# Per-map split of the softmax step, separate transpose and split-residual steps, and a rewritten step schedule in the differential-attention loop

A Trainium2 kernel in raw Bass, reviewed for correctness before it was run.

## The reference

~~~python
import math
import jax, jax.numpy as jnp
from jax import lax
import numpy as np
D_MODEL = 1024
BATCH = 1
SEQ = 1024
DEPTH = 1
CONV_WIDTH = D_MODEL // 2
CONV_K = 3
N_HEADS = 4
HEAD_DIM = D_MODEL // 16
V_DIM = 2 * HEAD_DIM
ATTN_WIDTH = N_HEADS * V_DIM
N_BRANCH = 2
D_FF = 4 * D_MODEL
Q_BLOCK = 128
EPS = 1e-6
IN_WIDTH = 3 * CONV_WIDTH + 3 * ATTN_WIDTH + N_BRANCH * D_MODEL
kernel_name = "hybrid_shortconv_diffattn_alibi_encoder"
def rmsnorm(x, g):
    xf = x.astype(jnp.float32)
    y = xf * lax.rsqrt(jnp.mean(xf * xf, axis=-1, keepdims=True) + EPS)
    return (y * g.astype(jnp.float32)).astype(x.dtype)
def alibi_slopes():
    i = jnp.arange(1, N_HEADS + 1, dtype=jnp.float32)
    return jnp.exp2(-8.0 * i / N_HEADS)
def diff_attention(q1, q2, k1, k2, v, lam):
    b, h, s, _ = q1.shape
    nb = s // Q_BLOCK
    scale = HEAD_DIM ** -0.5
    slopes = alibi_slopes()
    kpos = jnp.arange(s, dtype=jnp.float32)
    def to_blocks(q):
        return q.reshape(b, h, nb, Q_BLOCK, HEAD_DIM).transpose(2, 0, 1, 3, 4)
    starts = jnp.arange(nb, dtype=jnp.int32) * Q_BLOCK
    def block(args):
        q1b, q2b, start = args
        qpos = (start + jnp.arange(Q_BLOCK, dtype=jnp.int32)).astype(jnp.float32)
        bias = -slopes[:, None, None] * jnp.abs(qpos[:, None] - kpos[None, :])
        s1 = jnp.einsum('bhqd,bhkd->bhqk', q1b, k1).astype(jnp.float32) * scale + bias
        s2 = jnp.einsum('bhqd,bhkd->bhqk', q2b, k2).astype(jnp.float32) * scale + bias
        a = jax.nn.softmax(s1, axis=-1) - lam * jax.nn.softmax(s2, axis=-1)
        return jnp.einsum('bhqk,bhkv->bhqv', a.astype(v.dtype), v)
    o = lax.map(block, (to_blocks(q1), to_blocks(q2), starts))
    return o.transpose(1, 2, 0, 3, 4).reshape(b, h, s, V_DIM)
def mixing_block(u, w_in, b_gate, conv_w, w_conv_out, lambda_qk, subln_g,
                 w_attn_out, w_o, lam_init):
    b, s, _ = u.shape
    proj = u @ w_in
    cw, aw = CONV_WIDTH, ATTN_WIDTH
    offs = [cw, 2 * cw, 3 * cw, 3 * cw + aw, 3 * cw + 2 * aw, 3 * cw + 3 * aw]
    hc, bc, cc, q, k, v, gates = jnp.split(proj, offs, axis=-1)
    inner = cc * hc
    pad = jnp.pad(inner, ((0, 0), (CONV_K // 2, CONV_K // 2), (0, 0)))
    conv = pad[:, 0:s] * conv_w[0]
    for tap in range(1, CONV_K):
        conv = conv + pad[:, tap:tap + s] * conv_w[tap]
    y_conv = (bc * conv) @ w_conv_out
    q = q.reshape(b, s, N_HEADS, 2, HEAD_DIM)
    k = k.reshape(b, s, N_HEADS, 2, HEAD_DIM)
    q1 = q[:, :, :, 0].transpose(0, 2, 1, 3)
    q2 = q[:, :, :, 1].transpose(0, 2, 1, 3)
    k1 = k[:, :, :, 0].transpose(0, 2, 1, 3)
    k2 = k[:, :, :, 1].transpose(0, 2, 1, 3)
    vh = v.reshape(b, s, N_HEADS, V_DIM).transpose(0, 2, 1, 3)
    lq = lambda_qk.astype(jnp.float32)
    lam = (jnp.exp(jnp.sum(lq[0] * lq[1])) - jnp.exp(jnp.sum(lq[2] * lq[3]))
           + lam_init)
    o = diff_attention(q1, q2, k1, k2, vh, lam)
    o = rmsnorm(o, subln_g) * (1.0 - lam_init)
    o = o.transpose(0, 2, 1, 3).reshape(b, s, ATTN_WIDTH)
    y_attn = o @ w_attn_out
    g = jax.nn.sigmoid((gates + b_gate.reshape(-1)).astype(jnp.float32))
    g = g.reshape(b, s, N_BRANCH, D_MODEL)
    merged = (g[:, :, 0] * y_conv + g[:, :, 1] * y_attn).astype(u.dtype)
    return merged @ w_o
def setup_inputs(seed: int = 0) -> dict:
    key = jax.random.key(seed)
    ks = jax.random.split(key, 12)
    f32 = jnp.float32
    n = lambda k, shp: jax.random.normal(k, shp, dtype=f32)
    return {
        "x": n(ks[0], (BATCH, SEQ, D_MODEL)),
        "w_in": n(ks[1], (DEPTH, D_MODEL, IN_WIDTH)) * D_MODEL ** -0.5,
        "b_gate": 0.01 * n(ks[2], (DEPTH, N_BRANCH, D_MODEL)),
        "conv_w": n(ks[3], (DEPTH, CONV_K, CONV_WIDTH)) * CONV_K ** -0.5,
        "w_conv_out": n(ks[4], (DEPTH, CONV_WIDTH, D_MODEL)) * CONV_WIDTH ** -0.5,
        "lambda_qk": 0.1 * n(ks[5], (DEPTH, 4, HEAD_DIM)),
        "subln_g": 1.0 + 0.02 * n(ks[6], (DEPTH, V_DIM)),
        "w_attn_out": n(ks[7], (DEPTH, ATTN_WIDTH, D_MODEL)) * ATTN_WIDTH ** -0.5,
        "w_o": n(ks[8], (DEPTH, D_MODEL, D_MODEL)) * D_MODEL ** -0.5,
        "norm_g": 1.0 + 0.02 * n(ks[9], (DEPTH, 4, D_MODEL)),
        "w_ff1": n(ks[10], (DEPTH, D_MODEL, D_FF)) * D_MODEL ** -0.5,
        "w_ff2": n(ks[11], (DEPTH, D_FF, D_MODEL)) * D_FF ** -0.5,
    }
def reference(x, w_in, b_gate, conv_w, w_conv_out, lambda_qk, subln_g,
              w_attn_out, w_o, norm_g, w_ff1, w_ff2):
    h = x
    for l in range(DEPTH):
        lam_init = 0.8 - 0.6 * math.exp(-0.3 * l)
        u = rmsnorm(h, norm_g[l, 0])
        m = mixing_block(u, w_in[l], b_gate[l], conv_w[l], w_conv_out[l],
                         lambda_qk[l], subln_g[l], w_attn_out[l], w_o[l], lam_init)
        h = h + rmsnorm(m, norm_g[l, 1])
        u = rmsnorm(h, norm_g[l, 2])
        f = jnp.square(jax.nn.relu(u @ w_ff1[l])) @ w_ff2[l]
        h = h + rmsnorm(f, norm_g[l, 3])
    return h
_drawn_inputs = setup_inputs
def setup_inputs(seed=0):
    import zlib
    import numpy as np
    out = dict(_drawn_inputs(seed))
    spreads = {}
    factors = {'b_gate': 8.0, 'subln_g': 5.575}
    for name, (base, spread) in spreads.items():
        noise = np.random.default_rng([zlib.crc32(name.encode()), seed]).standard_normal(out[name].shape)
        drawn = base * np.exp(spread * noise) if base else spread * noise
        out[name] = __import__('jax').numpy.asarray(drawn.astype(out[name].dtype))
    for name, factor in factors.items():
        out[name] = (out[name] * factor).astype(out[name].dtype)
    return out
~~~

## The kernel before

This version passed the check below.

Parts that the change does not touch are left out, as marked.

~~~python
from contextlib import ExitStack
import concourse.bass as bass
from concourse import mybir
ALU = mybir.AluOpType
ACT = mybir.ActivationFunctionType
F32 = mybir.dt.float32
F32R = mybir.dt.float32r
P = 128
D = 1024
S = 1024
KT = D // P
TT = S // P
HALF = 512
NH = S // HALF
CONV_K = 3
CT = D // 2 // P
HEADS = 4
HD = D // 16
QB = S // P
FF = 4 * D
FFC = 4
CHUNKS = FF // P // FFC
EPS = 1e-6
LAM_INIT = 0.8 - 0.6
SCALE = HD ** -0.5
SLOPES = [2.0 ** (-8.0 * (h + 1) / HEADS) for h in range(HEADS)]
RING = 2
PAR_G = 0
PAR_B = PAR_G + 4 * KT
PAR_C = PAR_B + 2 * KT
PAR_S = PAR_C + CONV_K * CT
NPAR = PAR_S + 1
COL_H, COL_B, COL_C = 0, CT * P, 2 * CT * P
COL_Q = 3 * CT * P
COL_K = COL_Q + HEADS * P
COL_V = COL_K + HEADS * P
COL_G = COL_V + HEADS * P
TURN = [("q", 0), ("C", 7), ("q", 1), ("T", 7), ("k", 0), ("AV", 1), ("k", 1), ("v", 0), ("O", 1), ("v", 1),
        ("S", 0), ("h", 0), ("VT", 0), ("M", 0), ("h", 1), ("C", 0), ("S", 1), ("c", 0), ("T", 0), ("M", 1),
        ("c", 1), ("C", 1), ("S", 2), ("b", 0), ("T", 1), ("M", 2), ("b", 1), ("C", 2), ("S", 3), ("g", 0),
        ("T", 2), ("M", 3), ("g", 1), ("C", 3), ("S", 4), ("T", 3), ("M", 4), ("g", 2), ("C", 4), ("AV", 0), ("S", 5),
        ("T", 4), ("M", 5), ("g", 3), ("C", 5), ("O", 0), ("S", 6), ("T", 5), ("M", 6), ("C", 6), ("S", 7), ("T", 6),
        ("M", 7)]
FROM_LAST_HEAD = [("C", 7), ("T", 7), ("AV", 1), ("O", 1)]
FIRST_TURN = [x for x in TURN if x not in FROM_LAST_HEAD]
AFTER = [[("g", 0), ("C", 7), ("g", 1), ("T", 7), ("g", 2), ("AV", 1), ("ZS", 0), ("ZS", 1), ("g", 3), ("O", 1)],
         [("ZS", 2), ("ZS", 3), ("g", 0), ("OS", 0), ("OS", 1), ("g", 1), ("OS", 2), ("OS", 3), ("g", 2), ("g", 3)]]
PANELS = ["q", "k", "v", "h", "c", "b", "g"]
GATE_PANELS = 2
HEAD_PANELS = len(PANELS) - 1 + GATE_PANELS
HEAD_UNITS = 2 * HEAD_PANELS
GATE_TURNS = 2 * KT // GATE_PANELS
TB = {x: n for n, x in enumerate([x for x in FIRST_TURN if x[0] in ("VT", "T", "AV", "O")]
                                 + [x for x in FROM_LAST_HEAD if x[0] != "C"])}
TB_USES = len(TB)
PASSES = ((0, 0), (0, 1), (1, 0))
def unit_of(i, kind, n, after=False):
    if after:
        return i * (2 * GATE_PANELS) + (2 * HEADS * (len(PANELS) - 1) + n)
    return i * HEAD_UNITS + (2 * PANELS.index(kind) + n)
def panel_of(i, kind, n, after=False, ahead=0):
    per, first = (GATE_PANELS, HEADS * (len(PANELS) - 1)) if after else (HEAD_PANELS, PANELS.index(kind))
    j = first + n // 2 + ahead
    return i * per + j, j % RING, i * (per // RING) + j // RING
def tb_use(i, kind, n):
    return (i - ((kind, n) in FROM_LAST_HEAD)) * TB_USES + TB[kind, n]
def one(ap, i):
    return ap[:, bass.ds(i, 1)].rearrange("p o c -> p (o c)")
def build(nc, x, w_in, b_gate, conv_w, w_conv_out, lambda_qk, subln_g, w_attn_out, w_o, norm_g,
          w_ff1, w_ff2, out):
    ctx = ExitStack()
    def sb(name, shape, dt=F32, scope=None):
        return (scope or ctx).enter_context(nc.sbuf_tensor(name, shape, dt))
    def sem(name):
        return ctx.enter_context(nc.semaphore(name))
    with ctx:
        act_hl = [sb("act_hi", [P, KT, S], F32R), sb("act_lo", [P, KT, S], F32R)]
        w_raw = [sb(f"w_raw{s}", [P, KT, P]) for s in range(RING)]
        w_hl = [[sb(f"w_hi{s}", [P, KT, P], F32R), sb(f"w_lo{s}", [P, KT, P], F32R)] for s in range(RING)]
        ident = sb("ident", [P, P])
        ones = sb("ones", [P, P])
# ... lines 82 to 88 left out
        sub_gain = par[:, NPAR + 1:NPAR + 2]
        neg_max, exp_sum, recip = small[:, 0:2], small[:, 2:4], small[:, 4:6]
        weight2, eps, spare, maxima = small[:, 6:7], small[:, 7:8], small[:, 8:9], small[:, 10:12]
        dots, dot_exp, lam_diff = small[:, 12:14], small[:, 14:16], small[:, 16:17]
        with ExitStack() as scope:
            z = sb("z", [P, CT, S], scope=scope)
            o = sb("o", [P, HEADS, S], scope=scope)
            with ExitStack() as loop_scope:
                table = sb("alibi", [P, 2 * S - P], scope=loop_scope)
                inner = sb("inner", [P, S + 2], scope=loop_scope)
                with ExitStack() as s1:
# ... lines 100 to 128 left out
        psum = ctx.enter_context(nc.psum_tensor("psum", [P, 8, HALF], F32))
        SB, TBK = 2, 6
        gates = nc.dram_tensor("gates_scratch", [2, KT, P, S], F32, kind="Internal").ap()
# ... lines 132 to 138 left out
        dot_exp_ready = sem("lambda_exp_ready")
        row_sums = [sem(f"row_sums{s}") for s in range(2)]
        row_dev = sem("row_deviations")
        row_rstd = sem("row_rstd")
        xn_ready = sem("x_normed")
        xt_done = sem("x_transposed")
        u_hi = sem("u_hi")
        u_ready = sem("u_ready")
        w_landed = [sem(f"w_landed{s}") for s in range(RING)]
        w_hi = sem("w_hi_ready")
        w_split = sem("w_split")
        proj_done = sem("proj_done")
        qk_hi = sem("qk_hi")
        qk_ready = sem("qk_ready")
        vt_ready = sem("vt_ready")
        h_ready = sem("h_ready")
        c_ready = sem("c_times_h_ready")
        taps = sem("conv_taps")
        z_ready = sem("z_ready")
        bias_ready = sem("gate_bias_ready")
        gate_ready = sem("gate_ready")
        gate_stored = [sem(f"gate_stored{s}") for s in range(2)]
        tb_done = sem("tb_done")
        tb_hi = sem("tb_hi")
        tb_free = sem("tb_free")
        s_done = sem("scores_done")
        s_read = sem("scores_read")
        table_ready = sem("alibi_scaled")
        max_ready = sem("max_ready")
        exp_done = sem("exp_done")
        combine = sem("combine_steps")
        a_ready = sem("a_ready")
        zhi_ready = sem("z_hi_ready")
        zlo_ready = sem("z_lo_ready")
        osq_ready = sem("o_squares_ready")
        odev_ready = sem("o_deviations_ready")
        o_scaled = sem("o_scaled")
        ohi_ready = sem("o_hi_ready")
        olo_ready = sem("o_lo_ready")
        gate_landed = [sem(f"gate_landed{s}") for s in range(2)]
        br_done = sem("branches_done")
        br_read = sem("branches_read")
        merge_steps = sem("merge_steps")
        merged_ready = sem("merged_ready")
        wo_done = sem("wo_done")
        m_ready = sem("m_ready")
        msq_ready = sem("m_squares_ready")
        msq_added = sem("m_squares_added")
        x2_landed = sem("x2_landed")
        msum_done = sem("m_sums_done")
        dev_ready = sem("deviations_ready")
        rstd_ready = sem("rstd_ready")
        res_done = sem("residual_transposed")
        m_scaled = sem("m_scaled")
        h_sum_ready = sem("residual_added")
# ... lines 194 to 213 left out
        P_BR = HEADS * (len(PANELS) - 1) + 2 * KT
        P_WO = P_BR + KT
        P_FF = P_WO + KT
        FF_PANELS = FFC + KT // 2
        P_END = P_FF + CHUNKS * FF_PANELS
        GATE_UNITS = 2 * GATE_PANELS
        FF1_UNITS, FF2_UNITS = NH * FFC, NH * KT
        FF_UNITS = FF1_UNITS + FF2_UNITS
# ... lines 222 to 225 left out
        def wait(eng, semaphore, value):
            if not isinstance(value, int) or value > 0:
                eng.wait_ge(semaphore, value)
        block = ctx.enter_context(nc.Block())
# ... lines 230 to 290 left out
        def _(pool):
# ... lines 292 to 303 left out
            with pool.Fori(0, KT) as i:
                for h in range(NH):
                    pool.wait_ge(msq_ready, i * NH + (h + 1))
                    pool.wait_ge(msq_added, i * NH + (h + NH - 1))
                    nc.gpsimd.tensor_tensor(ssq[h][:], ssq[h][:], fsq[h][:], ALU.add).then_inc(msq_added, 1)
            pool.wait_ge(res_done, NH * KT)
            nc.gpsimd.memset(acc[:], 0.0).then_inc(acc_done, FF2_UNITS)
        @block.tensor
        def _(pe):
# ... lines 313 to 323 left out
            def turn_x(h):
                pe.wait_ge(xn_ready, (h + 1) * (TT // NH))
                for kt in range(KT):
# ... lines 327 to 331 left out
                    mm.then_inc(xt_done, 1)
            def walk(i, steps, after=False):
                for kind, n in steps:
                    if kind in PANELS:
# ... lines 336 to 357 left out
                    elif kind == "S":
                        if n == 0:
                            pe.wait_ge(qk_ready, i * 4 + 4)
                        wait(pe, s_read, i * QB + n)
                        for c in range(2):
                            for half in range(NH):
                                nc.tensor.matmul(psum[:, SB + 2 * c + half], q_st[c][:, n * P:(n + 1) * P],
                                                 k_st[c][:, half_cols[half]], start=True, stop=False)
                        for half in range(NH):
                            for c in range(2):
                                mm = nc.tensor.matmul(psum[:, SB + 2 * c + half], q_st[c][own[c], n * P:(n + 1) * P],
                                                      k_lo[own[c], half_cols[half]], start=False, stop=True)
                        mm.then_inc(s_done, 1)
                    elif kind in ("VT", "T"):
                        if kind == "VT":
                            pe.wait_ge(vt_ready, i * 2 + 2)
                        else:
                            pe.wait_ge(a_ready, i * QB + (n + 1 if n < 7 else 0))
                        wait(pe, tb_free, tb_use(i, kind, n))
                        src = vt if kind == "VT" else e[0]
                        for k in range(TT):
                            mm = nc.tensor.transpose(psum[:, TBK + k // 4, (k % 4) * P:(k % 4 + 1) * P],
                                                     src[:, k * P:(k + 1) * P], ident[:])
                        mm.then_inc(tb_done, 1)
                    elif kind == "AV":
                        pe.wait_ge(tb_free, tb_use(i, kind, n))
                        product(psum[:, TBK], lambda a, kt: v_hl[a][:, kt], lambda b, kt: at_hl[b][:, kt],
                                range(TT)).then_inc(tb_done, 1)
                    elif kind == "O":
                        pe.wait_ge(osq_ready, i * 2 - n + 1)
                        pe.wait_ge(tb_free, tb_use(i, kind, n))
                        nc.tensor.matmul(psum[:, TBK], ones[:], dev[:], start=True, stop=True).then_inc(tb_done, 1)
            turn_x(0)
            pe.wait_ge(u_ready, KT)
# ... lines 392 to 397 left out
            walk(HEADS, AFTER[0], True)
            pe.wait_ge(s_read, HEADS * QB)
            pe.wait_ge(tb_free, HEADS * TB_USES)
            pe.sem_inc(br_read, 4)
# ... lines 402 to 445 left out
            with pe.Fori(0, CHUNKS) as i:
# ... lines 447 to 456 left out
                for j in range(KT // 2):
                    slot = (FFC + j) % RING
                    pe.wait_ge(w_split, i * FF_PANELS + (P_FF + FFC + j + 1))
                    for dd in range(2):
                        for h in range(NH):
# ... lines 462 to 464 left out
                            if u < 4:
                                pe.wait_ge(relu_done, i * FF1_UNITS + (FF1_UNITS - 3 + u))
                            else:
                                pe.wait_ge(acc_done, i * FF2_UNITS + (FF2_UNITS + u - 3))
                            product(psum[:, u % 4], lambda a, kt: w_hl[slot][a][:, 2 * kt + dd],
# ... lines 470 to 486 left out
        def _(act):
# ... lines 488 to 498 left out
            act.wait_ge(dots_ready, 2)
            nc.scalar.activation(dot_exp, dots, ACT.Exp).then_inc(dot_exp_ready, 1)
            act.wait_ge(vec_setup, 1)
            for h in range(NH):
                for t in range(4 * h, 4 * h + 4, 2):
                    act.wait_ge(x_landed[t], 16)
                    wait(act, row_sums[0], t // 2)
                    nc.scalar.activation(xsq[0][:], xn[:, t], ACT.Square, accum_out=stats[:, t:t + 1]
                                         ).then_inc(row_sums[0], 1)
                for s in range(2):
                    act.wait_ge(row_sums[s], 2 * h + 2)
                nc.scalar.activation(stats[:, TT + 4 * h:TT + 4 * h + 4], stats[:, 4 * h:4 * h + 4], ACT.Sqrt,
                                     bias=eps, scale=1.0 / D).then_inc(row_dev, 1)
                if h == 0:
                    split_hi(0, 0, 0)
                    act.wait_ge(par_ready, 1)
                for kt in range(KT):
                    n = h * KT + kt
                    act.wait_ge(xt_done, n + 1)
                    nc.scalar.activation(act_hl[0][:, kt, half_cols[h]], psum[:, SB + n % 4], ACT.Copy,
                                         scale=par[:, PAR_G + kt:PAR_G + kt + 1]).then_inc(u_hi, 1)
            nc.scalar.preload_act_table(ACT.Exp)
            def walk(i, steps, after=False):
                for kind, n in steps:
                    if kind in PANELS:
                        h = n % NH
                        if kind not in "cb" or h == 0:
                            act.wait_ge(proj_done, unit_of(i, kind, n, after) + 1)
                        if kind == "q":
                            for c in range(2):
                                ins = nc.scalar.activation(q_st[c][own[c], half_cols[h]], psum[own[c], h], ACT.Copy)
                            ins.then_inc(qk_hi, 1)
                        elif kind == "k":
                            for c in range(2):
                                for rows in (own[c], other[c]):
                                    ins = nc.scalar.activation(k_st[c][rows, half_cols[h]], psum[own[c], h], ACT.Copy)
                            ins.then_inc(qk_hi, 1)
                        elif kind == "v":
                            wait(act, a_ready, i * QB)
                            nc.scalar.activation(vt[:, half_cols[h]], psum[:, h], ACT.Copy).then_inc(vt_ready, 1)
                        elif kind == "h":
                            nc.scalar.activation(inner[:, 1 + h * HALF:1 + (h + 1) * HALF], psum[:, h], ACT.Copy
                                                 ).then_inc(h_ready, 1)
                        elif kind == "g":
                            if n == 0:
                                act.wait_ge(bias_ready, i + 1)
                            wait(act, gate_stored[h], i * (16 * GATE_PANELS) + 16 * (n // 2))
                            nc.scalar.activation(staging[h][:], psum[:, h], ACT.Tanh, scale=0.5,
                                                 bias=gate_bias[:, n // 2:n // 2 + 1]).then_inc(gate_ready, 1)
                            act.wait_ge(gate_ready, i * GATE_UNITS + (n + 1))
                            act.dma_start(one(gates.rearrange("b k p s -> p (b k) s"), i * GATE_PANELS + n // 2)
                                          [:, half_cols[h]], staging[h][:]).then_inc(gate_stored[h], 16)
                        if h == 0:
                            split_hi(*panel_of(i, kind, n, after, 1))
                    elif kind == "M":
                        act.wait_ge(max_ready, i * QB + (n + 1))
                        for c in range(2):
                            nc.scalar.activation(e[c][:], e[c][:], ACT.Exp, scale=SCALE, bias=neg_max[:, c:c + 1],
                                                 accum_out=exp_sum[:, c:c + 1]).then_inc(exp_done, 1)
                    elif kind in ("VT", "T"):
                        act.wait_ge(tb_done, tb_use(i, kind, n) + 1)
                        dst = v_hl[0][:] if kind == "VT" else at_hl[0][:, :, (n % 4) * P:(n % 4 + 1) * P]
                        nc.scalar.activation(dst, tb_tiles, ACT.Copy).then_inc(tb_hi, 1)
                    elif kind == "AV":
                        wait(act, o_scaled, i * 2 - n)
                        act.wait_ge(tb_done, tb_use(i, kind, n) + 1)
                        nc.scalar.activation(dev[:], psum[:, TBK], ACT.Square).then_inc(osq_ready, 1)
                    elif kind == "O":
                        act.wait_ge(tb_done, tb_use(i, kind, n) + 1)
                        nc.scalar.activation(dev[:], psum[:, TBK], ACT.Sqrt, bias=eps, scale=1.0 / (2 * HD)
                                             ).then_inc(odev_ready, 1)
                    elif kind == "ZS":
                        act.wait_ge(z_ready, NH * HEADS)
                        act.wait_ge(s_read, QB * HEADS)
                        nc.scalar.activation(z_hl[0][:, n], z[:, n], ACT.Copy).then_inc(zhi_ready, 1)
                    elif kind == "OS":
                        act.wait_ge(tb_free, HEADS * TB_USES)
                        act.wait_ge(o_scaled, 2 * n + 2)
                        nc.scalar.activation(o_hl[0][:, n], o[:, n], ACT.Copy).then_inc(ohi_ready, 1)
            walk(0, FIRST_TURN)
            with act.Fori(1, HEADS) as i:
                walk(i, TURN)
            for n, steps in enumerate(AFTER):
                walk(HEADS + n, steps, True)
            nc.scalar.preload_act_table(ACT.Tanh)
            with act.Fori(HEADS + len(AFTER), GATE_TURNS) as i:
                walk(i, [("g", n) for n in range(GATE_UNITS)], True)
            nc.scalar.preload_act_table(ACT.Sqrt)
# ... lines 587 to 600 left out
            for h in range(NH):
                act.wait_ge(msum_done, h + 1)
                wait(act, rstd_ready, 2 * h)
                nc.scalar.activation(dev[:], psum[:, 4], ACT.Sqrt, bias=eps, scale=1.0 / D).then_inc(dev_ready, 1)
                for kt in range(KT):
                    n = h * KT + kt
# ... lines 607 to 609 left out
                act.wait_ge(rstd_ready, 2 * h + 1)
                nc.scalar.activation(dev[:], psum[:, 5], ACT.Sqrt, bias=eps, scale=1.0 / D).then_inc(dev_ready, 1)
                for kt in range(KT):
                    n = h * KT + kt
# ... lines 614 to 616 left out
            def chunk(i, last):
                for j in range(FF_PANELS):
                    if j < FFC:
                        for h in range(NH):
# ... lines 621 to 628 left out
                            nc.scalar.activation(fsq[h][:], relu[h][:], ACT.Square).then_inc(fsq_ready, 1)
                    elif not (last and j == FF_PANELS - 1):
                        act.wait_ge(ff_done, i * FF_UNITS + (FF1_UNITS + 4 * (j - FFC) + 1))
                        split_hi(i * FF_PANELS + (P_FF + j + 1), (j + 1) % RING,
# ... lines 633 to 651 left out
        def _(dve):
            vec = nc.vector
            def lo_part(dst_hl, idx, src, semaphore, gain=None):
                hi, lo = dst_hl[0][idx].bitcast(F32), dst_hl[1][idx]
                if gain is None:
                    return vec.tensor_tensor(lo, src, hi, ALU.subtract).then_inc(semaphore, 1)
                return vec.scalar_tensor_tensor(out=lo, in0=src, scalar=gain, in1=hi, op0=ALU.mult,
                                                op1=ALU.subtract).then_inc(semaphore, 1)
# ... lines 660 to 665 left out
            for c in range(2):
                wait(dve, dots_ready, c)
                vec.tensor_tensor_reduce(out=lq_junk[:], in0=lqk[:, 2 * c], in1=lqk[:, 2 * c + 1], scale=1.0,
                                         scalar=0.0, op0=ALU.mult, op1=ALU.add, accum_out=dots[:, c:c + 1]
                                         ).then_inc(dots_ready, 1)
            dve.wait_ge(par_t, 1)
            vec.tensor_copy(par[:, 0:NPAR], psum[:, 7, 0:NPAR]).then_inc(par_ready, 1)
            dve.wait_ge(par_ready, 1)
            vec.tensor_scalar(sub_gain, par[:, PAR_S:NPAR], 1.0 - LAM_INIT, None, ALU.mult).then_inc(vec_setup, 1)
            dve.wait_ge(setup, 5)
            vec.scalar_tensor_tensor(out=table[:], in0=table[:], scalar=-1.0, in1=table[:], op0=ALU.mult,
                                     op1=ALU.min).then_inc(vec_setup, 1)
            dve.wait_ge(vec_setup, 3)
            vec.tensor_scalar(table[:], table[:], SLOPES[0] / SCALE, None, ALU.mult).then_inc(table_ready, 1)
            dve.wait_ge(dot_exp_ready, 1)
            vec.tensor_tensor(lam_diff, dot_exp[:, 1:2], dot_exp[:, 0:1], ALU.subtract).then_inc(vec_setup, 1)
            dve.wait_ge(vec_setup, 4)
            vec.tensor_scalar(neg_lam, lam_diff, -LAM_INIT, None, ALU.add).then_inc(vec_setup, 1)
            for h in range(NH):
                for t in range(4 * h + 1, 4 * h + 4, 2):
                    dve.wait_ge(x_landed[t], 16)
                    wait(dve, row_sums[1], t // 2)
                    vec.tensor_tensor_reduce(out=xsq[1][:], in0=xn[:, t], in1=xn[:, t], scale=1.0, scalar=0.0,
                                             op0=ALU.mult, op1=ALU.add, accum_out=stats[:, t:t + 1]
                                             ).then_inc(row_sums[1], 1)
                dve.wait_ge(row_dev, h + 1)
# ... lines 692 to 694 left out
                for t in range(4 * h, 4 * h + 4):
                    vec.tensor_scalar(xn[:, t], xn[:, t], stats[:, TT + t:TT + t + 1], None, ALU.mult
                                      ).then_inc(xn_ready, 1)
                if h == 0:
                    split_lo(0, 0)
                for kt in range(KT):
                    n = h * KT + kt
                    dve.wait_ge(u_hi, n + 1)
                    lo_part(act_hl, (slice(None), kt, half_cols[h]), psum[:, SB + n % 4], u_ready,
                            par[:, PAR_G + kt:PAR_G + kt + 1])
            def walk(i, steps, after=False):
                for kind, n in steps:
                    if kind in PANELS:
# ... lines 708 to 710 left out
                        if kind in "qk":
                            dve.wait_ge(qk_hi, i * 4 + (2 * "qk".index(kind) + h + 1))
                            for c in range(2):
                                hi = (q_st if kind == "q" else k_st)[c][own[c], cols].bitcast(F32)
                                lo = q_st[c][other[c], cols] if kind == "q" else k_lo[own[c], cols]
                                ins = vec.tensor_tensor(lo, psum[own[c], h], hi, ALU.subtract)
                            ins.then_inc(qk_ready, 1)
                        elif kind == "c":
                            dve.wait_ge(proj_done, u + 1)
                            dve.wait_ge(h_ready, i * 2 + (h + 1))
                            span = inner[:, 1 + h * HALF:1 + (h + 1) * HALF]
                            vec.tensor_tensor(span, psum[:, h], span, ALU.mult).then_inc(c_ready, 1)
                            if h == 1:
                                for tap in range(CONV_K):
                                    wc = par[:, bass.ds(i + (PAR_C + tap * CT), 1)]
                                    win = inner[:, tap:tap + S]
                                    if tap == 0:
                                        dve.wait_ge(c_ready, i * 2 + 2)
                                        vec.tensor_scalar(one(z, i), win, wc, None, ALU.mult).then_inc(taps, 1)
                                    else:
                                        dve.wait_ge(taps, i * CONV_K + tap)
                                        vec.scalar_tensor_tensor(out=one(z, i), in0=win, scalar=wc, in1=one(z, i),
                                                                 op0=ALU.mult, op1=ALU.add).then_inc(taps, 1)
                        elif kind == "b":
                            dve.wait_ge(proj_done, u + 1)
                            dve.wait_ge(taps, i * CONV_K + CONV_K)
                            vec.tensor_tensor(one(z, i)[:, cols], psum[:, h], one(z, i)[:, cols], ALU.mult
                                              ).then_inc(z_ready, 1)
                        if (kind, n) == (("g", 0) if after else ("c", 0)):
                            wait(dve, gate_ready, i * GATE_UNITS)
                            vec.tensor_scalar(gate_bias[:], par[:, bass.ds(i * GATE_PANELS + PAR_B, GATE_PANELS)], 0.5,
                                              None, ALU.mult).then_inc(bias_ready, 1)
                        if h == 0:
                            split_lo(*panel_of(i, kind, n, after, 1)[:2])
                    elif kind == "M":
                        if n == 0 and not isinstance(i, int):
                            vec.tensor_scalar(table[:], table[:], SLOPES[1] / SLOPES[0], None, ALU.mult
                                              ).then_inc(table_ready, 1)
                        if n == 0:
                            dve.wait_ge(table_ready, i + 1)
                        dve.wait_ge(s_done, i * QB + (n + 1))
                        vec.memset(spare, 0.0)
                        start = S - P - P * n
                        for c in range(2):
                            ins = vec.tensor_tensor_reduce(
                                out=e[c][:], in0=psum[:, SB + 2 * c:SB + 2 * c + 2].rearrange("p b c -> p (b c)"),
                                in1=table[:, start:start + S], scale=1.0, scalar=-3.0e38, op0=ALU.add, op1=ALU.max,
                                accum_out=maxima[:, c:c + 1])
                        ins.then_inc(s_read, 1)
                        dve.wait_ge(s_read, i * QB + (n + 1))
                        vec.tensor_scalar(neg_max, maxima, -SCALE, None, ALU.mult).then_inc(max_ready, 1)
                    elif kind == "C":
                        blk = i * QB + (n if n < 7 else -1)
                        dve.wait_ge(exp_done, blk * 2 + 2)
                        vec.reciprocal(recip, exp_sum).then_inc(combine, 1)
                        dve.wait_ge(combine, blk * 3 + 1)
                        vec.tensor_scalar(weight2, recip[:, 1:2], neg_lam, None, ALU.mult).then_inc(combine, 1)
                        dve.wait_ge(combine, blk * 3 + 2)
                        vec.tensor_scalar(e[1][:], e[1][:], weight2, None, ALU.mult).then_inc(combine, 1)
                        dve.wait_ge(combine, blk * 3 + 3)
                        vec.scalar_tensor_tensor(out=e[0][:], in0=e[0][:], scalar=recip[:, 0:1], in1=e[1][:],
                                                 op0=ALU.mult, op1=ALU.add).then_inc(a_ready, 1)
                    elif kind in ("VT", "T"):
                        dve.wait_ge(tb_hi, i * (QB + 1) + {"VT": 1, "T": 2 + n if n < 7 else 0}[kind])
                        if kind == "VT":
                            lo_part(v_hl, slice(None), tb_tiles, tb_free)
                        else:
                            lo_part(at_hl, (slice(None), slice(None), slice((n % 4) * P, (n % 4 + 1) * P)), tb_tiles,
                                    tb_free)
                    elif kind == "AV":
                        dve.wait_ge(osq_ready, i * 2 - n + 1)
                        vec.tensor_scalar(one(o, i - n)[:, half_cols[n]], psum[:, TBK], 1.0, None, ALU.mult
                                          ).then_inc(tb_free, 1)
                    elif kind == "O":
                        k = i * 2 - n
                        dve.wait_ge(odev_ready, k + 1)
                        vec.reciprocal(dev[:], dev[:]).then_inc(tb_free, 1)
                        dve.wait_ge(tb_free, tb_use(i, kind, n) + 1)
                        span = one(o, i - n)[:, half_cols[n]]
                        vec.scalar_tensor_tensor(out=span, in0=span, scalar=sub_gain, in1=dev[:], op0=ALU.mult,
                                                 op1=ALU.mult).then_inc(o_scaled, 1)
                    elif kind == "ZS":
                        dve.wait_ge(zhi_ready, n + 1)
                        lo_part(z_hl, (slice(None), n), z[:, n], zlo_ready)
                    elif kind == "OS":
                        dve.wait_ge(ohi_ready, n + 1)
                        lo_part(o_hl, (slice(None), n), o[:, n], olo_ready)
            walk(0, FIRST_TURN)
            with dve.Fori(1, HEADS) as i:
                walk(i, TURN)
            for n, steps in enumerate(AFTER):
                walk(HEADS + n, steps, True)
            with dve.Fori(HEADS + len(AFTER), GATE_TURNS) as i:
                walk(i, [("g", n) for n in range(GATE_UNITS)], True)
            with dve.Fori(0, KT // RING) as i:
                for j in range(RING):
                    for h in range(NH):
                        n = NH * j + h
                        for br in range(2):
# ... lines 810 to 812 left out
                            vec.scalar_tensor_tensor(out=prod[br][:], in0=gate_in[h][:, br], scalar=1.0,
                                                     in1=psum[:, 2 * h + br], op0=ALU.add, op1=ALU.mult
                                                     ).then_inc(br_read, 1)
                            if br == 0 and h == 0:
                                split_lo(i * RING + (P_BR + j + 1), (j + 1) % RING)
                        dve.wait_ge(br_read, i * (4 * RING) + (4 + 2 * n + 2))
                        vec.tensor_tensor(prod[2][:], prod[0][:], prod[1][:], ALU.add).then_inc(merge_steps, 1)
                        hi = one(act_hl[0], i * RING + j)[:, half_cols[h]]
                        lo = one(act_hl[1], i * RING + j)[:, half_cols[h]]
                        dve.wait_ge(merge_steps, i * (4 * RING) + (2 * n + 1))
                        vec.tensor_scalar(hi, prod[2][:], 0.5, None, ALU.mult).then_inc(merge_steps, 1)
                        dve.wait_ge(merge_steps, i * (4 * RING) + (2 * n + 2))
                        vec.scalar_tensor_tensor(out=lo, in0=prod[2][:], scalar=0.5, in1=hi.bitcast(F32),
                                                 op0=ALU.mult, op1=ALU.subtract).then_inc(merged_ready, 1)
            with dve.Fori(0, KT // RING) as i:
                for j in range(RING):
                    for h in range(NH):
                        dve.wait_ge(msq_ready, i * (RING * NH) + (NH * j + h + 1))
                        vec.tensor_scalar(one(m, i * RING + j)[:, half_cols[h]], psum[:, h], 1.0, None, ALU.mult
                                          ).then_inc(m_ready, 1)
                        if h == 0:
# ... lines 834 to 838 left out
            def scale_by(out_ap, in_ap, norm, kt, semaphore):
                col = PAR_G + norm * KT + kt
                vec.scalar_tensor_tensor(out=out_ap, in0=in_ap, scalar=par[:, col:col + 1], in1=rstd[:],
                                         op0=ALU.mult, op1=ALU.mult).then_inc(semaphore, 1)
            for h in range(NH):
                inverse(2 * h)
# ... lines 845 to 848 left out
                for kt in range(KT):
# ... lines 850 to 852 left out
                    dve.wait_ge(res_done, n + 1)
                    vec.tensor_tensor(span, psum[:, n % 4], span, ALU.add).then_inc(h_sum_ready, 1)
                inverse(2 * h + 1)
                dve.wait_ge(h_sum_ready, (h + 1) * KT)
# ... lines 857 to 864 left out
            def chunk(i, last):
                for j in range(FF_PANELS):
# ... lines 867 to 875 left out
                    else:
                        for dd in range(2):
                            for h in range(NH):
# ... lines 879 to 881 left out
                                span = acc[:, 2 * (j - FFC) + dd, half_cols[h]]
                                vec.tensor_tensor(span, psum[:, u % 4], span, ALU.add).then_inc(acc_done, 1)
                                if dd == 0 and h == 0 and not (last and j == FF_PANELS - 1):
                                    split_lo(i * FF_PANELS + (P_FF + j + 1), (j + 1) % RING)
# ... lines 886 to 889 left out
            for h in range(NH):
# ... lines 891 to 893 left out
                for kt in range(KT):
                    dve.wait_ge(y_scaled, h * KT + kt + 1)
                    vec.tensor_tensor(m[:, kt, half_cols[h]], m[:, kt, half_cols[h]], acc[:, kt, half_cols[h]],
                                      ALU.add).then_inc(y_ready, 1)
            for t in range(TT):
                dve.wait_ge(yt_done, t + 1)
                wait(dve, stored[t % 2], 16 * (t // 2))
                vec.tensor_copy(ost[t % 2][:, HALF:D], psum[:, 2 * (t % 2) + 1]).then_inc(ost_ready[t % 2], 1)
NAMES = ["x", "w_in", "b_gate", "conv_w", "w_conv_out", "lambda_qk", "subln_g", "w_attn_out", "w_o", "norm_g",
         "w_ff1", "w_ff2"]
def kernel(**inputs):
# ... lines 905 to 909 left out
    for name in NAMES:
        a = np.ascontiguousarray(inputs[name])
        arrays[f"in_{name}"] = a
        args.append(nc.dram_tensor(f"in_{name}", a.shape, mybir.dt.from_np(a.dtype), kind="ExternalInput").ap())
    args.append(nc.dram_tensor("out_0", (1, S, D), F32, kind="ExternalOutput").ap())
# ... lines 915 to 918 left out
~~~

## The change

The schedule is now written as short strings, and the score-reading step becomes two: `X` handles the second attention map and `M` the first, each with its own max, negated max and Exp. Vector's residual part of the transposed weights gets its own step, `TL`, so that it can sit behind the next block's score reads. With this, map 1 of block n+1 can be read and exponentiated while the tensor engine still transposes block n out of `e[0]`, and only `M` has to wait for that transpose. The steps after the last head are spread among the gate projections in the same way.

~~~diff
--- before.py
+++ after.py
@@ -34,25 +34,23 @@
 COL_Q = 3 * CT * P
 COL_K = COL_Q + HEADS * P
 COL_V = COL_K + HEADS * P
 COL_G = COL_V + HEADS * P
-TURN = [("q", 0), ("C", 7), ("q", 1), ("T", 7), ("k", 0), ("AV", 1), ("k", 1), ("v", 0), ("O", 1), ("v", 1),
-        ("S", 0), ("h", 0), ("VT", 0), ("M", 0), ("h", 1), ("C", 0), ("S", 1), ("c", 0), ("T", 0), ("M", 1),
-        ("c", 1), ("C", 1), ("S", 2), ("b", 0), ("T", 1), ("M", 2), ("b", 1), ("C", 2), ("S", 3), ("g", 0),
-        ("T", 2), ("M", 3), ("g", 1), ("C", 3), ("S", 4), ("T", 3), ("M", 4), ("g", 2), ("C", 4), ("AV", 0), ("S", 5),
-        ("T", 4), ("M", 5), ("g", 3), ("C", 5), ("O", 0), ("S", 6), ("T", 5), ("M", 6), ("C", 6), ("S", 7), ("T", 6),
-        ("M", 7)]
-FROM_LAST_HEAD = [("C", 7), ("T", 7), ("AV", 1), ("O", 1)]
+def steps(text):
+    return [(word[:-1], int(word[-1])) for word in text.split()]
+TURN = steps("C7 q0 q1 T7 TL7 k0 AV1 k1 v0 O1 v1 S0 h0 VT0 X0 M0 C0 h1 S1 X1 T0 M1 TL0 C1 c0 S2 X2 T1 M2 TL1 "
+             "C2 c1 S3 X3 b0 T2 M3 TL2 C3 b1 S4 X4 g0 T3 M4 TL3 C4 g1 AV0 S5 X5 T4 M5 TL4 C5 O0 g2 S6 X6 T5 M6 "
+             "TL5 C6 g3 S7 X7 T6 M7 TL6")
+FROM_LAST_HEAD = steps("C7 T7 TL7 AV1 O1")
 FIRST_TURN = [x for x in TURN if x not in FROM_LAST_HEAD]
-AFTER = [[("g", 0), ("C", 7), ("g", 1), ("T", 7), ("g", 2), ("AV", 1), ("ZS", 0), ("ZS", 1), ("g", 3), ("O", 1)],
-         [("ZS", 2), ("ZS", 3), ("g", 0), ("OS", 0), ("OS", 1), ("g", 1), ("OS", 2), ("OS", 3), ("g", 2), ("g", 3)]]
+AFTER = [steps("C7 g0 T7 TL7 g1 AV1 ZS0 ZS1 g2 O1 ZS2 g3"), steps("ZS3 OS0 g0 OS1 g1 OS2 g2 OS3 g3")]
 PANELS = ["q", "k", "v", "h", "c", "b", "g"]
 GATE_PANELS = 2
 HEAD_PANELS = len(PANELS) - 1 + GATE_PANELS
 HEAD_UNITS = 2 * HEAD_PANELS
 GATE_TURNS = 2 * KT // GATE_PANELS
 TB = {x: n for n, x in enumerate([x for x in FIRST_TURN if x[0] in ("VT", "T", "AV", "O")]
-                                 + [x for x in FROM_LAST_HEAD if x[0] != "C"])}
+                                 + [x for x in FROM_LAST_HEAD if x[0] in ("T", "AV", "O")])}
 TB_USES = len(TB)
 PASSES = ((0, 0), (0, 1), (1, 0))
 def unit_of(i, kind, n, after=False):
     if after:
@@ -162,8 +160,9 @@
         tb_hi = sem("tb_hi")
         tb_free = sem("tb_free")
         s_done = sem("scores_done")
         s_read = sem("scores_read")
+        map1_read = sem("map1_read")
         table_ready = sem("alibi_scaled")
         max_ready = sem("max_ready")
         exp_done = sem("exp_done")
         combine = sem("combine_steps")
@@ -549,13 +548,13 @@
                             act.dma_start(one(gates.rearrange("b k p s -> p (b k) s"), i * GATE_PANELS + n // 2)
                                           [:, half_cols[h]], staging[h][:]).then_inc(gate_stored[h], 16)
                         if h == 0:
                             split_hi(*panel_of(i, kind, n, after, 1))
-                    elif kind == "M":
-                        act.wait_ge(max_ready, i * QB + (n + 1))
-                        for c in range(2):
-                            nc.scalar.activation(e[c][:], e[c][:], ACT.Exp, scale=SCALE, bias=neg_max[:, c:c + 1],
-                                                 accum_out=exp_sum[:, c:c + 1]).then_inc(exp_done, 1)
+                    elif kind in "XM":
+                        c = "MX".index(kind)
+                        act.wait_ge(max_ready, i * (2 * QB) + (2 * n + 2 - c))
+                        nc.scalar.activation(e[c][:], e[c][:], ACT.Exp, scale=SCALE, bias=neg_max[:, c:c + 1],
+                                             accum_out=exp_sum[:, c:c + 1]).then_inc(exp_done, 1)
                     elif kind in ("VT", "T"):
                         act.wait_ge(tb_done, tb_use(i, kind, n) + 1)
                         dst = v_hl[0][:] if kind == "VT" else at_hl[0][:, :, (n % 4) * P:(n % 4 + 1) * P]
                         nc.scalar.activation(dst, tb_tiles, ACT.Copy).then_inc(tb_hi, 1)
@@ -741,25 +740,31 @@
                             vec.tensor_scalar(gate_bias[:], par[:, bass.ds(i * GATE_PANELS + PAR_B, GATE_PANELS)], 0.5,
                                               None, ALU.mult).then_inc(bias_ready, 1)
                         if h == 0:
                             split_lo(*panel_of(i, kind, n, after, 1)[:2])
-                    elif kind == "M":
-                        if n == 0 and not isinstance(i, int):
+                    elif kind in "XM":
+                        c = "MX".index(kind)
+                        if (kind, n) == ("X", 0) and not isinstance(i, int):
                             vec.tensor_scalar(table[:], table[:], SLOPES[1] / SLOPES[0], None, ALU.mult
                                               ).then_inc(table_ready, 1)
-                        if n == 0:
+                        if (kind, n) == ("X", 0):
                             dve.wait_ge(table_ready, i + 1)
-                        dve.wait_ge(s_done, i * QB + (n + 1))
+                        if kind == "X":
+                            dve.wait_ge(s_done, i * QB + (n + 1))
+                            if n > 0:
+                                dve.wait_ge(a_ready, i * QB + n)
+                        elif n > 0:
+                            dve.wait_ge(tb_done, tb_use(i, "T", n - 1) + 1)
                         vec.memset(spare, 0.0)
                         start = S - P - P * n
-                        for c in range(2):
-                            ins = vec.tensor_tensor_reduce(
-                                out=e[c][:], in0=psum[:, SB + 2 * c:SB + 2 * c + 2].rearrange("p b c -> p (b c)"),
-                                in1=table[:, start:start + S], scale=1.0, scalar=-3.0e38, op0=ALU.add, op1=ALU.max,
-                                accum_out=maxima[:, c:c + 1])
-                        ins.then_inc(s_read, 1)
-                        dve.wait_ge(s_read, i * QB + (n + 1))
-                        vec.tensor_scalar(neg_max, maxima, -SCALE, None, ALU.mult).then_inc(max_ready, 1)
+                        read = (s_read, map1_read)[c]
+                        vec.tensor_tensor_reduce(
+                            out=e[c][:], in0=psum[:, SB + 2 * c:SB + 2 * c + 2].rearrange("p b c -> p (b c)"),
+                            in1=table[:, start:start + S], scale=1.0, scalar=-3.0e38, op0=ALU.add, op1=ALU.max,
+                            accum_out=maxima[:, c:c + 1]).then_inc(read, 1)
+                        dve.wait_ge(read, i * QB + (n + 1))
+                        vec.tensor_scalar(neg_max[:, c:c + 1], maxima[:, c:c + 1], -SCALE, None, ALU.mult
+                                          ).then_inc(max_ready, 1)
                     elif kind == "C":
                         blk = i * QB + (n if n < 7 else -1)
                         dve.wait_ge(exp_done, blk * 2 + 2)
                         vec.reciprocal(recip, exp_sum).then_inc(combine, 1)
@@ -769,10 +774,10 @@
                         vec.tensor_scalar(e[1][:], e[1][:], weight2, None, ALU.mult).then_inc(combine, 1)
                         dve.wait_ge(combine, blk * 3 + 3)
                         vec.scalar_tensor_tensor(out=e[0][:], in0=e[0][:], scalar=recip[:, 0:1], in1=e[1][:],
                                                  op0=ALU.mult, op1=ALU.add).then_inc(a_ready, 1)
-                    elif kind in ("VT", "T"):
-                        dve.wait_ge(tb_hi, i * (QB + 1) + {"VT": 1, "T": 2 + n if n < 7 else 0}[kind])
+                    elif kind in ("VT", "TL"):
+                        dve.wait_ge(tb_hi, i * (QB + 1) + {"VT": 1, "TL": 2 + n if n < 7 else 0}[kind])
                         if kind == "VT":
                             lo_part(v_hl, slice(None), tb_tiles, tb_free)
                         else:
                             lo_part(at_hl, (slice(None), slice(None), slice((n % 4) * P, (n % 4 + 1) * P)), tb_tiles,
~~~

## The check

The check is the build for the chip, then a run in the instruction-level simulator with its race detector on. The run must end, and the outputs must be finite and agree with the reference within bounds. The ways it can end:

A. it passes
B. a data race: two accesses to the same memory (SBUF, PSUM or DRAM) that nothing orders, a PSUM bank conflict among them
C. a semaphore race: a wait that different increments can meet, or an increment or clear that is not ordered with a wait and can change what the wait sees
D. deadlock or hang: instructions wait on each other for ever, whether the build finds the cycle, the simulator stops, or the run times out
E. NaN or inf turns up in an output or on the way
F. wrong values: finite, but they differ from the reference by more than the check allows
G. a read of memory that was never written or still holds another tile's data, or an access out of bounds
H. the build refuses the kernel: no space, an operand or instruction that the hardware rules do not allow, or a check of the builder such as low-precision accumulation
I. the chip stops the program with an error

## The review, before the run

**Step parsing and dispatch.** `word[:-1], int(word[-1])` turns "TL7" into `("TL", 7)`. The string holds S, X, M, C, T and TL 0..7, g0..g3 and every other panel pair once. Scalar ignores `TL` and Vector ignores `T`. `kind in "XM"` matches only those two kinds. The parameter named `steps` shadows the module function only locally.

**Map index.** `"MX".index(kind)` gives M=0 and X=1. Thus X reads banks 4–5 into `e[1]` and M reads banks 2–3 into `e[0]`, matching `psum[:, SB + 2 * c + half]` in S.

**Score banks.** PE's S n waits `s_read >= i*QB + n`, which M(n-1) now raises. Vector has already waited on `map1_read` for X(n-1), so both bank pairs are free. M has no `s_done` wait, but X n waited for the last matmul of S n, which covers all four banks. The final waits for 32 on `s_read` still hold.

**`e[0]`, the place that deserves the least trust.** Formerly Vector's T step preceded the next M; now TL(n-1) follows M n. The replacement is `dve.wait_ge(tb_done, tb_use(i, "T", n - 1) + 1)`.
- The use order is VT0=0, T0..T3=1..4, AV0=5, T4=6, O0=7, T5=8, T6=9, T7=10, AV1=11, O1=12, so `TB_USES` is 13.
- M5 in head 0 waits for 7, which is exactly the end of T4.
- M0 needs no wait, because TL7 came earlier in the turn and implies that T7 finished.

**`e[1]`.** X n waits `a_ready >= i*QB + n`, which is the last operation of C(n-1). X0 is covered through TL7, T7 and `a_ready`. The `a_ready` wait at the v step suggests that `vt` may share `e[1]`'s bytes. VT0's Vector part still precedes X0 and waits for the transpose.

**Small columns.** Each map waits for its own reduction before negating the max, so no same-engine read is left unguarded (the Trainium skill, "VectorE: DVE Perf Modes", warns of that). `neg_max`, `maxima` and `exp_sum` are rewritten only after C of the previous block, which waits for both Exps. Vector writing `neg_max[:, 0:1]` while Scalar reads column 1 touches separate bytes.

**Counts.** `max_ready` rises by 16 per head; X waits for 16i+2n+1 and M for 16i+2n+2, in Vector's order. `exp_done` still gains 2 per block. `tb_hi` gains 9 per head; TL n waits for 9i+2+n, and TL7 for 9i of the next turn. The order of `tb_free` increments on Vector (VT, TL0–3, AV0, TL4, O0, TL5, TL6, TL7, AV1, O1) equals the PE use order.

**Deadlock.** Every visible wait names an earlier step in the list, or PE, then Scalar, then Vector within one step, except that Scalar waits for Vector in X and M (`max_ready`) and, after the loop, in g0 (`bias_ready`).
- M5 needs T4, which needs AV0's `tb_free` (6), and AV0 precedes M5 on Vector.
- O0 needs TL4 (7), which precedes it.
- T5 needs O0 (8), and O0 precedes M6.
- S(n+1) follows M n.
- Panel units keep their order, so ring and bank waits are unchanged.

**PSUM conflicts.** M reads banks 2–3 while T(n-1) may be in Scalar's hands in banks 6–7. TL reads banks 6–7 only after `tb_hi`. `at_hl` columns are rewritten only after a later `tb_done`, so AV has finished.

**Table.** It is rescaled at X0, after M7's and X7's reads were both waited for. `table_ready` covers X0 and hence M0.

**After the loop.** C7, T7, TL7, AV1, O1 keep their order with i=4. ZS0 still follows Scalar's AV1, and ZS2 still follows O1. OS0 now precedes g0 but keeps its waits on `tb_free` 52 and `o_scaled`.

**Numerics.** The arithmetic is unchanged for both maps.

The remaining risk lies in omitted PE panel lines and overlapping allocations. They were valid before, and the relative orders they appear to need are kept.

A 0.89, B 0.04, C 0.01, D 0.03, E 0.005, F 0.01, G 0.005, H 0.01, I 0.00
Forecast: A

## The result

The version passed the check.

## An earlier try

An earlier version of this change failed with a data race:

~~~text
RaceCondition: Single-core race (core 0)
WRITE(e1) without proper synchronization with prior op READ(e1) which is DVE instruction #71, but this WRITE is only synchronized with DVE instructions through #70.
Prior Instruction I-4307 : DVE TensorScalarPtr wait:S[combine_steps]>=3 out=[dt.float32@e0_set:[[1024, 128], [1, 1024]]] in=[dt.float32@e0_set:[[1024, 128], [1, 1024]], dt.float32@small_set+4:[[20, 128], [1, 1]], dt.float32@e1_set:[[1024, 128], [1, 1024]]] op0=AluOpType.mult reverse0=False op1=AluOpType.add reverse1=False apply_transpose=False is_tensor_scalar_addr=False is_scalar_tensor_tensor=True is_tensor_tensor_scan=False negate_second_output=False  update:S[a_ready]++1
Current Instruction I-4310 : DVE TENSOR_TENSOR_REDUCE_ADD_MAX out=[dt.float32@e1_set:[[1024, 128], [1, 1024]], dt.float32@small_set+11:[[20, 128], [1, 1]]] in=[dt.float32@psum_set+2048:[[4096, 128], [1, 1024]], dt.float32@alibi_set+768:[[1920, 128], [1, 1024]], -300000000000000000000000000000000000000, 1] isa_opcode=174 verify=True op_name=TENSOR_TENSOR_REDUCE_ADD_MAX rd1_en=True subdim=0 shape=CustomDveShape.TTSS imm2=0.0 row=2 perf_max=0 stateful=False 
~~~

From that version to this one:

~~~diff
--- before.py
+++ after.py
@@ -744,18 +744,20 @@
                     elif kind in "XM":
                         c = "MX".index(kind)
                         if (kind, n) == ("X", 0) and not isinstance(i, int):
                             vec.tensor_scalar(table[:], table[:], SLOPES[1] / SLOPES[0], None, ALU.mult
                                               ).then_inc(table_ready, 1)
                         if (kind, n) == ("X", 0):
                             dve.wait_ge(table_ready, i + 1)
                         if kind == "X":
                             dve.wait_ge(s_done, i * QB + (n + 1))
+                            if n > 0:
+                                dve.wait_ge(a_ready, i * QB + n)
                         elif n > 0:
                             dve.wait_ge(tb_done, tb_use(i, "T", n - 1) + 1)
                         vec.memset(spare, 0.0)
                         start = S - P - P * n
                         read = (s_read, map1_read)[c]
                         vec.tensor_tensor_reduce(
                             out=e[c][:], in0=psum[:, SB + 2 * c:SB + 2 * c + 2].rearrange("p b c -> p (b c)"),
                             in1=table[:, start:start + S], scale=1.0, scalar=-3.0e38, op0=ALU.add, op1=ALU.max,
                             accum_out=maxima[:, c:c + 1]).then_inc(read, 1)
~~~

## Which parts matter

Each of these was run through the same check:

- the change without its part at lines 553 to 557 (from `elif kind == "M":`) of the kernel before: failed with a data race ("RaceCondition: Single-core race (core 0) / READ(e0) without proper synchronization with prior op WRITE(e0) which is DVE instruction #65, but this READ is only synchronized with DVE instructions through #63. / Prior Instruction I-4293 : DVE TENSOR_TENSOR_REDUCE_ADD_MAX out=[dt.float32@e0_set:[[1024, 128], [1, 1024]], dt.float32@small_set+10:[[20, 128], [1, 1]]] in=[dt.float32@psum_set+1024:[[4096, 128], [1, 1024]], dt.float32@alibi_set+896:[[1920, 128], [1, 1024]], -300000000000000000000000000000000000000, 1] isa_opcode=174 verify=True op_name=TENSOR_TENS")
- the change without its part at lines 745 to 761 (from `elif kind == "M":`) of the kernel before: deadlocked ("DeadlockException: Deadlock detected! / simulate(): machine quiescent with 27 timeline(s) still parked — deadlock: /   core 0 I-3255: parked on DeviceAcquire { device: Engine { engine: Activation, component: WAIT_STAGE }, role: OTHER, parts: DeviceParts { mask: 65535, mode: 0 } }")
- the change without its part at lines 773 to 774 (from `elif kind in ("VT", "T"):`) of the kernel before: passed the check

## Why

The change moves the read of map 1 ahead of the transpose of the previous block. Every ordering that the transpose used to supply to that read therefore has to be stated again or found elsewhere. The passing run covers all heads. The earlier try and the part-removal runs show which pieces carry the load.

**`e[1]` at X.** In the old list Vector ran C0, then T0, then M1. T0's wait on `tb_hi` implied that the tensor engine had transposed `e[0]`, which implied `a_ready`, the last operation of C0. So M1's write of `e[1]` was ordered after C0's read of it.

In the new list X1 comes before T0, and that chain is gone. The earlier try shows the result. The write goes to `e1` from `psum_set+2048`, bank 4, with table offset 768, which is S − P − P·n for n = 1. The unordered prior operation is C's final `scalar_tensor_tensor`, which waits on `combine_steps` and increments `a_ready`. Both instructions are on Vector, and program order alone did not satisfy the detector.

The cure is `dve.wait_ge(a_ready, i * QB + n)`. C(n−1) of head i makes exactly the (8i+n)-th increment: in head i > 0 the previous head's C7 makes increment 8i and C0 makes 8i+1. X0 needs no such wait: in head 0 no C precedes it, and in later heads the preceding TL7 waits for `tb_hi` of T7, which needed C7.

**`e[0]` at M.** TL(n−1) now follows M n, so M must wait for the transpose by itself: `dve.wait_ge(tb_done, tb_use(i, "T", n - 1) + 1)`. The uses in head 0 are VT0 = 0, T0–T3 = 1–4, AV0 = 5 and T4 = 6, so M5 waits for 7, the end of T4. Leaving out only this wait was not run. By reading, M could then overwrite `e[0]` before or while the transposes read it.

**`max_ready` per map.** Vector raises it twice per block, X first. Scalar waits for `i * (2 * QB) + (2 * n + 2 - c)`, which is 1 at X0 and 2 at M0. The two halves of this contract must change together, and the runs show both mismatches.

- With Scalar's old branch kept, M0 waits for 1, which X0 alone supplies. Its Exp of `e0` then reads the bytes of M0's reduction unordered. The printed prior write has table offset 896, which is n = 0, and `psum_set+1024`, bank 2.
- With Vector's old branch kept, `max_ready` rises once per block. In code order Vector runs M0, C0, M1, and Scalar runs X0, M0. Scalar's X0 passes on 1, and Scalar's M0 then waits for 2, which only Vector's M1 would give. Vector stops earlier, at C0, on `exp_done` 2, of which Scalar has given 1. The run deadlocked with an instruction parked on the Activation engine.

**PSUM banks.** S n waits for `s_read` from M(n−1). Vector waited for `map1_read` in X(n−1) before it went on, so both bank pairs have been read.

**The TL step.** The version without the edit at lines 773 to 774 also passed. There Vector takes the residual at T, before M n, and skips TL. Either place keeps the order of `tb_free` increments equal to the tensor engine's use order. The deferral is a matter of schedule and correctness does not need it.

**Not settled.** No run separates the rewritten lists from the rest, and none removes the `map1_read` wait before the negation or the `tb_done` wait alone. The omitted lines, among them the tensor engine's panel waits, rest on the pass alone.

## On a chip

The pass shows that the orderings hold under the simulator's race detector; the Trainium skill, "ScalarE: Activation LUTs", measures Exp off by up to 165 ULP. Whether the new order of steps is any faster on a chip rests on nothing shown.

## The review in hindsight

The forecast was right. The deciding steps were "X n waits `a_ready >= i*QB + n`, which is the last operation of C(n-1)" and the counted `max_ready` values 16i+2n+1 and 16i+2n+2, which the part-removal runs confirm as the contract between Scalar and Vector.

One weak point is the ranking. It named `e[0]` as the place that deserves the least trust and gave the order of X's write after C's read of `e[1]` one correct sentence without the reason. The earlier try failed on `e[1]`. The review did not say that the old order got this protection for free from Vector's T step before M, nor that X now runs ahead of that step, so that at X1, for one, nothing printed but the added wait orders the two. Comparing "C0 … T0, M1" in the old list with "C0 h1 S1 X1 T0" in the new one would have shown it.

## What to carry to other kernels

When a step is moved earlier in a schedule, list the orderings it used to inherit from the steps it now passes, and give each one that nothing else supplies a wait of its own, even where writer and reader share an engine. When one increment per block becomes two, recount the waits on both sides together: the runs here turned one stale side into a race and the other into a deadlock.
